# Normalised trunk block with attention, Hyena and differential attention branches, gated merge

A Trainium2 kernel in Tile, and a series of changes to it. Each change is traced through the code, then its result is given.

The kernel streams its weights as `NU` units of 128 by 2048 through three `raw` slots, and `split_half` turns each half into a high and a low F32R part for the matmuls. Trip i of the main loop evacuates earlier units, splits unit i + 1, loads unit i + 3, and, except in the last two trips, issues unit i's matmuls in two halves. Between those halves, from trip 3 on, `step` advances each of the generator queues `tasks["a"]` and `tasks["b"]` by one `yield`; a task that yielded "late" is advanced after the second half instead. Units below `i_conv` multiply by the unnormalised `xg` and are scaled by `rstd` afterwards, while later input units read the normalised `hT` that `t_norm` builds. Semaphores and slot waits follow from the order in which the code writes and reads tiles, so a value must be written earlier in that order than it is read.

## The inputs

The reference program's inputs, by name, type and shape:

~~~text
x: float32 [1, 256, 2048]
norm_g: float32 [1, 2048]
final_g: float32 [2048]
w_in: float32 [1, 2048, 24576]
merge_b: float32 [1, 3, 2048]
rel_bias: float32 [32, 32]
hy_conv: float32 [1, 3, 3072]
hy_w1: float32 [1, 33, 64]
hy_b1: float32 [1, 64]
hy_freq: float32 [1, 2, 64]
hy_w2: float32 [1, 64, 64]
hy_b2: float32 [1, 64]
hy_w3: float32 [1, 64, 4096]
hy_skip: float32 [1, 2, 1024]
diff_lam: float32 [1, 4, 64]
diff_g: float32 [1, 128]
w_proj: float32 [1, 3, 1024, 2048]
w_out: float32 [1, 2048, 2048]
~~~

## The kernel

This version passes the check below. Parts that the changes do not touch are left out, as marked.

~~~python
import math
from contextlib import ExitStack
import numpy as np
import concourse.bass as bass
import concourse.tile as tile
from concourse import mybir
from concourse._compat import with_exitstack
F32 = mybir.dt.float32
F32R = mybir.dt.float32r
AF = mybir.ActivationFunctionType
OP = mybir.AluOpType
S = 256
D = 2048
KT = 16
BW = 1024
HEADS = 8
NEG = 1e30
EPS = 1e-6
PSUM = bass.MemoryType.PSUM
DRAM = bass.MemoryType.DRAM
TWO_PI = 2.0 * math.pi
MAGIC = 12582912.0
# ... lines 23 to 25 left out
PI_CLAMP = 3.1415925
def _plan():
# ... lines 28 to 31 left out
    def a(kind, cols, n, src="w_in", **k):
        nk = 2048 // n
        for t in range(KT // nk):
            units.append(dict(kind=kind, lay="a", cols=cols, n=n, nk=nk, t=t, src=src,
                              last=(t == KT // nk - 1), **k))
# ... lines 37 to 58 left out
    for n in range(3):
        for dp in range(8):
            for j in range(2):
                b("merge", cols_m + n * D + (2 * dp + j) * 128, n=n, d=2 * dp + j)
            units.append(dict(kind="proj", lay="p", n=n, dp=dp))
    for ch in range(4):
        a("out", [ch * 512 + 128 * j for j in range(4)], 512, src="w_out", ch=ch)
    return units
UNITS = _plan()
NU = len(UNITS)
def _stream(w_in, w_proj, w_out):
    ws = np.empty((NU, 128, 2048), w_in.dtype)
    wi = w_in.reshape(KT, 128, -1)
    wo = w_out.reshape(KT, 128, -1)
    wp = w_proj.reshape(3, 8, 128, D)
    for i, u in enumerate(UNITS):
        if u["lay"] == "b":
            ws[i].reshape(128, KT, 128)[:] = wi[:, :, u["c"]:u["c"] + 128].transpose(1, 0, 2)
        elif u["lay"] == "a":
            src = wi if u["src"] == "w_in" else wo
            dst = ws[i].reshape(128, u["nk"], u["n"])
            for j, c in enumerate(u["cols"]):
                dst[:, :, 128 * j:128 * j + 128] = \
                    src[u["t"] * u["nk"]:(u["t"] + 1) * u["nk"], :, c:c + 128].transpose(1, 0, 2)
        else:
            dst = ws[i].reshape(128, 2, 8, 128)
            for j in range(2):
                c = (2 * u["dp"] + j) * 128
                dst[:, j] = wp[u["n"], :, :, c:c + 128].transpose(1, 0, 2)
    return ws
def _order():
    return np.concatenate([np.arange(0, S, 2), np.arange(1, S, 2)])
def _bucket(rel):
    rel = np.asarray(rel)
    nb, me = 16, 8
    n = np.abs(rel)
    nf = np.maximum(n, 1).astype(np.float64)
    large = me + np.floor(np.log(nf / me) / math.log(1024 / me) * (nb - me) + 1e-9).astype(np.int64)
    large = np.minimum(large, nb - 1)
    return (rel > 0) * nb + np.where(n < me, n, large)
def _constants():
# ... lines 100 to 117 left out
    L = S
# ... lines 119 to 129 left out
@with_exitstack
def trunk_kernel(ctx: ExitStack, tc: tile.TileContext, A, out, dbg=None):
    nc = tc.nc
    ctx.enter_context(tc.manual_schedule())
    base = ctx.enter_context(tc.tile_pool(name="base", bufs=1))
    psum = ctx.enter_context(tc.tile_pool(name="psum", bufs=1, space=PSUM))
    dram = ctx.enter_context(tc.tile_pool(name="dram", bufs=1, space=DRAM))
    phase = {}
    raw, hl, acc_of = {}, {}, {}
    def load(i):
        if i < NU:
            raw[i] = base.tile([128, 2048], F32, name=f"raw{i}", tag="raw", bufs=3)
            if i == 0:
                for h in range(2):
                    nc.scalar.dma_start(raw[i][:, 1024 * h:1024 * h + 1024], A["ws"][i][:, 1024 * h:1024 * h + 1024])
            else:
                nc.sync.dma_start(raw[i], A["ws"][i])
    def split_half(i, h):
        if i >= NU:
            return
        t = base.tile([128, 2, 1024], F32R, name=f"hl{i}_{h}", tag="hl", bufs=4)
        hl[i, h] = t
        src = raw[i][:, 1024 * h:1024 * h + 1024]
        nc.scalar.copy(t[:, 0], src)
        nc.vector.tensor_tensor(t[:, 1], src, t[:, 0].bitcast(F32), op=OP.subtract)
    def k1(name):
        return base.tile([128, 256], F32, name=name, tag="k1", bufs=8)
    def slab(name, shape, dt=F32):
        return base.tile(shape, dt, name=name, tag="slab", bufs=14)
    def k4(name, shape, dt=F32):
        return phase["ab"].tile(shape, dt, name=name, tag="k4", bufs=6)
    ab_ctx = ExitStack()
    phase["ab"] = ab_ctx.enter_context(tc.tile_pool(name="ab", bufs=1))
    ones = base.tile([128, 128], F32, name="ones")
    nc.vector.memset(ones, 1.0)
    eps = base.tile([128, 1], F32, name="eps")
    nc.vector.memset(eps, EPS)
    warm = base.tile([128, 1], F32, name="warm")
    norm_g = base.tile([128, KT], F32, name="norm_g")
    nc.scalar.dma_start(norm_g, A["norm_g"])
    xt = []
    for c in range(4):
        t = k4(f"xt{c}", [128, 4, 256])
        nc.sync.dma_start(t, A["xT"][:, 4 * c:4 * c + 4, :])
        xt.append(t)
        if c == 0:
            load(0)
    for i in (1, 2):
        load(i)
    nc.scalar.activation(warm, eps, AF.Sqrt)
    def const(name, shape, eng=None, tag=None):
        if tag:
            t = base.tile(shape, F32, name=name, tag="k1", bufs=8)
        else:
            t = base.tile(shape, F32, name=name)
        (eng or nc.gpsimd).dma_start(t, A[name])
        return t
    oh = slab("oh", [35, 768])
    nc.gpsimd.dma_start(oh, A["onehot"])
    tabl = const("tabl", [35, 32])
    wps = psum.tile([128, 128], F32, name="wps", tag="pa")
    def warm_up(n):
        for j in range(n):
            nc.tensor.matmul(wps, ones, ones, start=j == 0, stop=j == n - 1)
    warm_up(18)
    ps_strip = psum.tile([32, 2, 512], F32, name="ps_strip", tag="pb")
    for j in range(2):
        nc.tensor.matmul(ps_strip[:, j, 0:384], tabl, oh[:, 384 * j:384 * j + 384], start=True, stop=True)
    warm_up(10)
    sq = [k4(f"sq{j}", [128, 4, 256]) for j in range(2)]
    sq += [slab(f"sq{j}", [128, 4, 256]) for j in (2, 3)]
    for c in range(4):
        nc.gpsimd.tensor_tensor(sq[c], xt[c], xt[c], op=OP.mult)
    for c in (0, 2):
        nc.gpsimd.tensor_tensor(sq[c], sq[c], sq[c + 1], op=OP.add)
    w1 = const("w1", [33, 128], tag="k1")
    zT = const("zT", [33, 256], tag="k1")
    fparam = const("fparam", [128, 4])
    w2 = const("w2", [64, 128], tag="k1")
    dft = slab("dft", [128, 4, 128])
    nc.gpsimd.dma_start(dft, A["dft"])
    idft = const("idft", [128, 4, 128])
    ident = const("ident", [128, 128])
    convw = const("convw", [128, 24, 3])
    merge_b = const("merge_b", [128, 48])
    diff_g = const("diff_g", [128, 1])
    convraw = []
    for j in range(2):
        t = base.tile([128, 260], F32, name=f"convraw{j}")
        nc.vector.memset(t[:, 0:1], 0.0)
        nc.vector.memset(t[:, 258:260], 0.0)
        convraw.append(t)
    xg = []
    for c in range(4):
        for k in range(4):
            if k % 2 == 0:
                t = slab(f"xg{c}_{k}", [128, 2, 512], F32R)
                xg.append(t)
            g = norm_g[:, 4 * c + k:4 * c + k + 1]
            o = t[:, k % 2]
            nc.scalar.activation(o[:, 0:256], xt[c][:, k], AF.Copy, scale=g)
            nc.vector.scalar_tensor_tensor(o[:, 256:512], xt[c][:, k], g, o[:, 0:256].bitcast(F32),
                                           op0=OP.mult, op1=OP.subtract)
        if c < 2:
            split_half(0, c)
    hT = base.tile([128, KT, 512], F32R, name="hT")
    rstd = base.tile([128, 256], F32, name="rstd")
    def stats_sum():
        for a, b in ((sq[0], sq[2]), (sq[0][:, 0:2], sq[0][:, 2:4]), (sq[0][:, 0], sq[0][:, 1])):
            nc.vector.tensor_tensor(a, a, b, op=OP.add)
        return sq[0][:, 0]
    def stats_rstd(tot):
        pst = psum.tile([128, 256], F32, name="pst", tag="pa")
        nc.tensor.matmul(pst, ones, tot, start=True, stop=True)
        std = k1("std")
        nc.scalar.activation(std, pst, AF.Sqrt, scale=1.0 / D, bias=eps)
        nc.vector.reciprocal(rstd, std)
    def t_norm():
        t = {}
        for c in range(10):
            if c >= 2:
                j = c - 2
                hi, lo = hT[:, 2 * j:2 * j + 2, 0:256], hT[:, 2 * j:2 * j + 2, 256:512]
                nc.vector.tensor_tensor(lo, t[j], hi.bitcast(F32), op=OP.subtract)
            if 1 <= c < 9:
                j = c - 1
                nc.scalar.copy(hT[:, 2 * j:2 * j + 2, 0:256], t[j])
            if c < 8:
                t[c] = k4(f"hf{c}", [128, 2, 256])
                for k in range(2):
                    nc.vector.scalar_tensor_tensor(t[c][:, k], xt[c // 2][:, 2 * (c % 2) + k],
                                                   norm_g[:, 2 * c + k:2 * c + k + 1], rstd,
                                                   op0=OP.mult, op1=OP.mult)
            yield
    strips = dram.tile([32, 3, 256], F32, name="strips")
    def t_strips():
        st = k4("strip_sb", [32, 2, 384])
        nc.scalar.copy(st, ps_strip[:, :, 0:384])
        nc.gpsimd.dma_start(strips.rearrange("h s m -> h (s m)"), st.rearrange("h a m -> h (a m)"))
        yield
    hidHL = base.tile([128, 256], F32R, name="hidHL")
    dftHL = base.tile([128, 2, 4, 128], F32R, name="dftHL")
    idftHL = base.tile([128, 2, 4, 128], F32R, name="idftHL")
    def sine(ps, j, name):
        arg = k1(name + "a")
        nc.vector.tensor_scalar(arg, ps, fparam[:, 2 * j:2 * j + 1], fparam[:, 2 * j + 1:2 * j + 2],
                                op0=OP.add, op1=OP.mult)
        kk = k1(name + "k")
        nc.vector.tensor_scalar(kk, arg, 1.0 / TWO_PI, MAGIC, op0=OP.mult, op1=OP.add)
        nc.vector.tensor_scalar(kk, kk, MAGIC, None, op0=OP.subtract)
        for cst in (_C1, _C2, _C3):
            nc.vector.scalar_tensor_tensor(arg, kk, -cst, arg, op0=OP.mult, op1=OP.add)
        nc.vector.tensor_scalar(arg, arg, PI_CLAMP, -PI_CLAMP, op0=OP.min, op1=OP.max)
        o = k1(name + "s")
        nc.scalar.activation(o, arg, AF.Sin)
        return o
    def t_hidden():
        ps = psum.tile([128, 256], F32, name="ps_h1", tag="pb")
        nc.tensor.matmul(ps, w1, zT, start=True, stop=True)
        h1 = sine(ps, 0, "h1")
        yield
        ps = psum.tile([128, 256], F32, name="ps_h2", tag="pb")
        nc.tensor.matmul(ps, w2, h1[0:64], start=True, stop=True)
        h2 = sine(ps, 1, "h2")
        nc.scalar.copy(hidHL, h2)
        nc.vector.tensor_tensor(hidHL[64:128], h2[64:128], hidHL[64:128].bitcast(F32), op=OP.subtract)
        yield
        nc.scalar.copy(dftHL[:, 0], dft)
        nc.vector.tensor_tensor(dftHL[:, 1], dft, dftHL[:, 0].bitcast(F32), op=OP.subtract)
        nc.scalar.copy(idftHL[:, 0], idft)
        nc.vector.tensor_tensor(idftHL[:, 1], idft, idftHL[:, 0].bitcast(F32), op=OP.subtract)
        yield
    def mm3(o, lh, ll, rh, rl, start, stop):
        nc.tensor.matmul(o, lh, rh, start=start, stop=False)
        nc.tensor.matmul(o, lh, rl, start=False, stop=False)
        nc.tensor.matmul(o, ll, rh, start=False, stop=stop)
    def split2(x, nm):
        hi = slab(nm + "hi", [128, 2, 2, 256], F32R)
        lo = slab(nm + "lo", [128, 2, 2, 256], F32R)
        nc.scalar.copy(hi, x)
        nc.vector.tensor_tensor(lo, x, hi.bitcast(F32), op=OP.subtract)
        return hi, lo
    def forward(xh, xl, zname):
        ps = psum.tile([128, 2, 2, 256], F32, name="ps_f" + zname, tag="pb")
        for par in range(2):
            for f in range(2):
                mm3(ps[:, par, f], dftHL[:, 0, 2 * par + f], dftHL[:, 1, 2 * par + f],
                    xh(par, f), xl(par, f), True, True)
        ev = phase["ab"].tile([128, 2, 256], F32, name="ev" + zname, tag="ev", bufs=1)
        nc.scalar.copy(ev, ps[:, 0])
        z = k4(zname, [128, 2, 2, 256])
        nc.vector.tensor_tensor(z[:, :, 0], ev, ps[:, 1], op=OP.add)
        nc.vector.tensor_tensor(z[:, :, 1], ev, ps[:, 1], op=OP.subtract)
        return z
    decay = {}
    G = {}
    def filt_load(qd, o):
        w3 = k4(f"w3_{qd}_{o}", [128, 2, 256])
        nc.gpsimd.dma_start(w3, A["w3"][qd, o])
        sk = k1(f"sk{qd}_{o}")
        nc.gpsimd.dma_start(sk[0:1], A["skip"][o:o + 1, 256 * qd:256 * qd + 256])
        if o == 0:
            dc = phase["ab"].tile([128, 2, 256], F32, name=f"dc{qd}", tag="dc", bufs=1)
            nc.gpsimd.dma_start(dc, A["decay"][qd])
            decay[qd] = dc
        return w3, sk
    def t_filter(qd, o):
        w3, sk = filt_load(qd, o)
        yield
        sd = k4(f"sd{qd}_{o}", [128, 2, 256])
        nc.vector.tensor_tensor(sd[:, 0], w3[:, 0], w3[:, 1], op=OP.add)
        nc.vector.tensor_tensor(sd[:, 1], w3[:, 0], w3[:, 1], op=OP.subtract)
        wh = k4(f"wh{qd}_{o}", [128, 2, 512], F32R)
        sdf = sd.rearrange("p a b -> p (a b)")
        nc.scalar.copy(wh[:, 0], sdf)
        nc.vector.tensor_tensor(wh[:, 1], sdf, wh[:, 0].bitcast(F32), op=OP.subtract)
        yield
        ps = psum.tile([128, 2, 2, 256], F32, name=f"ps_ef{qd}_{o}", tag="pb")
        for tt in range(2):
            for j in range(2):
                nc.tensor.matmul(ps[:, tt], hidHL[:, 128 * tt:128 * tt + 128], wh[:, j],
                                 start=j == 0, stop=j == 1)
        ef = k4(f"ef{qd}_{o}", [128, 2, 2, 256])
        for tt in range(2):
            nc.vector.tensor_tensor(ef[:, tt], ps[:, tt],
                                    decay[qd][:, tt:tt + 1].to_broadcast([128, 2, 256]), op=OP.mult)
        nc.vector.tensor_tensor(ef[0:1, 0, 0], ef[0:1, 0, 0], sk[0:1], op=OP.add)
        efh, efl = split2(ef, f"ef{qd}_{o}")
        yield
        G[qd, o] = forward(lambda par, f: efh[:, par, f], lambda par, f: efl[:, par, f], f"G{qd}_{o}")
        yield
    U = {}
    def spectra(z, g, nm):
        p1 = z
        p2 = k4("p2" + nm, [128, 2, 2, 256])
        nc.vector.tensor_tensor(p2, z, g[:, ::-1], op=OP.mult)
        nc.vector.tensor_tensor(p1, z, g, op=OP.mult)
        yield
        nc.vector.tensor_tensor(p1[:, 0], p1[:, 0], p1[:, 1], op=OP.subtract)
        nc.vector.tensor_tensor(p1[:, 1], p2[:, 0], p2[:, 1], op=OP.add)
        nc.vector.tensor_tensor(p2[:, 0], p1[:, :, 0], p1[:, :, 1], op=OP.add)
        nc.vector.tensor_tensor(p2[:, 1], p1[:, :, 0], p1[:, :, 1], op=OP.subtract)
        yield
        return p2
    def t_hyena(qd):
        yield
        ps = psum.tile([128, 2, 2, 256], F32, name=f"ps_t{qd}", tag="pb")
        for s in range(2):
            for ct in range(2):
                for tt in range(2):
                    nc.tensor.transpose(ps[:, s, tt, 128 * ct:128 * ct + 128],
                                        U[qd, s, ct][:, 128 * tt:128 * tt + 128], ident)
        vh = k4(f"vh{qd}", [128, 2, 2, 256], F32R)
        nc.scalar.copy(vh[:, 0], ps[:, 0])
        nc.vector.tensor_tensor(vh[:, 1], ps[:, 0], vh[:, 0].bitcast(F32), op=OP.subtract)
        x1 = phase["ab"].tile([128, 2, 256], F32, name=f"x1_{qd}", tag="x1", bufs=1)
        nc.scalar.copy(x1, ps[:, 1])
        yield
        z = forward(lambda par, f: vh[:, 0, par], lambda par, f: vh[:, 1, par], f"Z{qd}_0")
        yield
        p = yield from spectra(z, G[qd, 0], f"{qd}_0")
        ph, pl = split2(p, f"p{qd}")
        yield
        ps = psum.tile([128, 2, 256], F32, name=f"ps_i{qd}", tag="pb")
        for par in range(2):
            for f in range(2):
                mm3(ps[:, par], idftHL[:, 0, 2 * par + f], idftHL[:, 1, 2 * par + f],
                    ph[:, par, f], pl[:, par, f], f == 0, f == 1)
        z1 = k4(f"z1_{qd}", [128, 2, 256])
        nc.vector.tensor_tensor(z1, x1, ps, op=OP.mult)
        zh = k4(f"zh{qd}", [128, 2, 2, 256], F32R)
        nc.scalar.copy(zh[:, 0], z1)
        nc.vector.tensor_tensor(zh[:, 1], z1, zh[:, 0].bitcast(F32), op=OP.subtract)
        yield
        yield from t_filter(qd, 1)
        z = forward(lambda par, f: zh[:, 0, par], lambda par, f: zh[:, 1, par], f"Z{qd}_1")
        yield
        p = yield from spectra(z, G[qd, 1], f"{qd}_1")
        ps = psum.tile([128, 2, 256], F32, name=f"ps_o{qd}", tag="pb")
        for ct in range(2):
            for par in range(2):
                for f in range(2):
                    nc.tensor.matmul(ps[:, ct, 128 * par:128 * par + 128],
                                     p[:, par, f, 128 * ct:128 * ct + 128], idft[:, 2 * par + f],
                                     start=f == 0, stop=f == 1)
        b = br[1][qd // 2][:, 2 * (qd % 2):2 * (qd % 2) + 2]
        nc.vector.tensor_tensor(b, ps, b, op=OP.mult)
        yield
    QK, V = {}, {}
# ... lines 419 to 421 left out
    ABIAS = {}
    def load_abias(h):
        t = phase["ab"].tile([128, 6, 128], F32, name=f"ab{h}", tag="ab", bufs=2)
        nc.gpsimd.dma_start(t[:, 0:3], toeplitz(h, 0, 3))
        nc.gpsimd.dma_start(t[:, 3:5], toeplitz(8 + h, 1, 2, 8 * 768))
        ABIAS[h] = t
    def t_attn_a(h):
# ... lines 429 to 431 left out
        lg = psum.tile([128, 2, 512], F32, name=f"lg{h}", tag="pa")
# ... lines 433 to 437 left out
        P = k4(f"P{h}", [128, 2, 512])
        mx = base.tile([128, 2], F32, name=f"mx{h}", tag="mx", bufs=2)
        sm = base.tile([128, 2], F32, name=f"sm{h}", tag="sm", bufs=2)
        for qt in range(2):
            if qt == 0:
                bias = ab[:, 1:5]
                shp = lambda x: x.rearrange("p (s j) -> p s j", j=128)
            else:
                bias = ab.rearrange("p (a b) j -> p a b j", a=2)[:, :, 0:2].rearrange("p a b j -> p a (b j)")
                shp = lambda x: x.rearrange("p (s j) -> p s j", j=256)
            nc.vector.tensor_tensor_reduce(out=shp(P[:, qt]), in0=shp(lg[:, qt]), in1=bias, scale=1.0,
                                           scalar=3e38, op0=OP.add, op1=OP.min,
                                           accum_out=mx[:, qt:qt + 1])
            nc.scalar.activation(P[:, qt], P[:, qt], AF.Exp, scale=-1.0, bias=mx[:, qt:qt + 1],
                                 accum_out=sm[:, qt:qt + 1])
        rc = base.tile([128, 2], F32, name=f"rc{h}", tag="rc", bufs=2)
# ... lines 454 to 459 left out
        pt = psum.tile([128, 8, 128], F32, name=f"pt{h}", tag="pa")
# ... lines 461 to 473 left out
        av = psum.tile([128, 2, 128], F32, name=f"av{h}", tag="pa")
# ... lines 475 to 484 left out
    CBIAS = {}
    def load_cbias(h):
        t = phase["c"].tile([128, 3, 128], F32, name=f"cb{h}", tag="cb", bufs=2)
        nc.gpsimd.dma_start(t, toeplitz(24 + h, 0, 3))
        CBIAS[h] = t
    nlam = base.tile([128, 1], F32, name="nlam")
    def lam_init():
        lamp = k1("lamp").rearrange("p (a d) -> p a d", a=4)
        nc.gpsimd.dma_start(lamp, bass.AP(tensor=A["lamp"].tensor, offset=A["lamp"].offset,
                                          ap=[[0, 128], [64, 4], [1, 64]]))
        pr = k1("lam_p")
        prv = pr[:, 0:128].rearrange("p (a d) -> p a d", a=2)
        lv = lamp.rearrange("p (a b) d -> p a b d", a=2)
        nc.vector.tensor_tensor(prv, lv[:, :, 0], lv[:, :, 1], op=OP.mult)
        e = base.tile([128, 2], F32, name="lam_e")
# ... lines 500 to 503 left out
    def t_attn_c(h):
        qk, v, cb = QK["c", h], V["c", h // 4], CBIAS[h]
        v0 = 128 * (h % 4)
        lg = psum.tile([128, 2, 2, 256], F32, name=f"clg{h}", tag="pa")
# ... lines 508 to 512 left out
        P = phase["c"].tile([128, 2, 2, 256], F32, name=f"cP{h}", tag="cP", bufs=1)
        mx = base.tile([128, 4], F32, name=f"cmx{h}", tag="cmx", bufs=2)
        sm = base.tile([128, 4], F32, name=f"csm{h}", tag="csm", bufs=2)
        for qt in range(2):
            bias = cb[:, 1 - qt:3 - qt].rearrange("p s j -> p (s j)")
            for m in range(2):
                j = 2 * qt + m
                nc.vector.tensor_tensor_reduce(out=P[:, qt, m], in0=lg[:, m, qt], in1=bias, scale=1.0,
                                               scalar=3e38, op0=OP.add, op1=OP.min,
                                               accum_out=mx[:, j:j + 1])
                nc.scalar.activation(P[:, qt, m], P[:, qt, m], AF.Exp, scale=-1.0, bias=mx[:, j:j + 1],
                                     accum_out=sm[:, j:j + 1])
        rc = base.tile([128, 2, 2], F32, name=f"crc{h}", tag="crc", bufs=2)
# ... lines 526 to 530 left out
                                           op0=OP.mult, op1=OP.add)
        if h + 2 < HEADS:
            load_cbias(h + 2)
        yield "late"
        pt = psum.tile([128, 2, 256], F32, name=f"cpt{h}", tag="pa")
        for kt in range(2):
            for qt in range(2):
                nc.tensor.transpose(pt[:, kt, 128 * qt:128 * qt + 128],
                                    P[:, qt, 0, 128 * kt:128 * kt + 128], ident)
        PT = phase["c"].tile([128, 2, 2, 256], F32R, name=f"cPT{h}", tag="cPT", bufs=1)
        nc.scalar.copy(PT[:, 0], pt)
        nc.vector.tensor_tensor(PT[:, 1], pt, PT[:, 0].bitcast(F32), op=OP.subtract)
        yield
        av = psum.tile([128, 2, 128], F32, name=f"cav{h}", tag="pa")
        avf = av.rearrange("p a i -> p (a i)")
        for kt in range(2):
            mm3(avf, v[0][:, kt, v0:v0 + 128], v[1][:, kt, v0:v0 + 128], PT[:, 0, kt], PT[:, 1, kt],
                kt == 0, kt == 1)
        nc.scalar.copy(CO["o"][:, h].rearrange("p (a i) -> p a i", a=2)[:, :, ::-1], av)
        yield
    CO = {}
    def t_cnorm():
        co = CO["o"]
        ms = base.tile([128, 16], F32, name="ms")
        ps = psum.tile([128, 16], F32, name="ps_ms", tag="pb")
        prev = None
        for hp in range(5):
            if prev is not None:
                for j in range(4):
                    c = 4 * (hp - 1) + j
                    nc.tensor.matmul(ps[:, c:c + 1], prev[:, j // 2, 128 * (j % 2):128 * (j % 2) + 128],
                                     ones[:, 0:1], start=True, stop=True)
            if hp < 4:
                prev = phase["c"].tile([128, 2, 256], F32, name=f"csq{hp}", tag="qkc", bufs=3)
                nc.scalar.activation(prev, co[:, 2 * hp:2 * hp + 2], AF.Square)
                yield
        nc.scalar.activation(ms, ps, AF.Sqrt, scale=1.0 / 128, bias=eps)
        nc.vector.reciprocal(ms, ms)
        nc.vector.tensor_scalar(ms, ms, 1.0 - (0.8 - 0.6 * math.exp(0.0)), None, op0=OP.mult)
        yield
        for j in range(2):
            pb = psum.tile([128, 8, 128], F32, name=f"ps_bc{j}", tag="pb")
            for c in range(8):
                cc = 8 * j + c
                nc.tensor.transpose(pb[:, c], ms[:, cc:cc + 1].to_broadcast([128, 128]), ident)
            b = br[2][j].rearrange("p h i -> p (h i)")
            cj = co[:, 4 * j:4 * j + 4].rearrange("p h i -> p (h i)")
            nc.vector.scalar_tensor_tensor(b, cj, diff_g, b, op0=OP.mult, op1=OP.mult)
            nc.vector.tensor_tensor(b, pb.rearrange("p c i -> p (c i)"), b, op=OP.mult)
            yield
    BHL = {}
    def t_bsplit(n, alloc):
        tiles = []
        for j in range(4):
            t = alloc(f"bhl{n}_{j}", [128, 2, 512], F32R)
            src = br[n][j // 2][:, 2 * (j % 2):2 * (j % 2) + 2]
            nc.scalar.copy(t[:, :, 0:256], src)
            nc.vector.tensor_tensor(t[:, :, 256:512], src, t[:, :, 0:256].bitcast(F32), op=OP.subtract)
            tiles.append(t)
            BHL[n] = tiles
            yield
    def slab2(name, shape, dt=F32):
        return phase["n"].tile(shape, dt, name=name, tag="slab2", bufs=6)
    br = [[], [], []]
    y = []
    yHL = []
    sg = {}
    xres = []
    fin = {}
    acc_a = {}
    def new_acc(i, j=0):
        t = psum.tile([128, 512], F32, name=f"acc{i}_{j}", tag="acc", bufs=4)
        return t
    def mm_unit(i, h, ms=(0, 1)):
        u = UNITS[i]
        t = hl[i, h]
        if u["lay"] in "bp":
            if u["lay"] == "p":
                acc = acc_of[i, h] = new_acc(i, h)
                ks, first, last = range(8), True, True
            else:
                if h == 0:
                    acc_of[i] = new_acc(i)
                acc = acc_of[i]
                ks, first, last = range(8 * h, 8 * h + 8), h == 0, h == 1
            for j, kt in enumerate(ks):
                if u["lay"] == "p":
                    m = BHL[u["n"]][kt // 2][:, kt % 2]
                elif i < i_conv:
                    m = xg[kt // 2][:, kt % 2]
                else:
                    m = hT[:, kt]
                nc.tensor.matmul(acc, t[:, 0, 128 * j:128 * j + 128], m,
                                 start=first and j == 0, stop=False)
                nc.tensor.matmul(acc[:, 0:256], t[:, 1, 128 * j:128 * j + 128], m[:, 0:256],
                                 start=False, stop=last and j == 7)
        else:
            n, nk = u["n"], u["nk"]
            if u["t"] == 0 and h == 0 and 0 in ms:
                acc_a["cur"] = [new_acc(i, m) for m in range(2)]
            acc = acc_a["cur"]
            for j in range(nk // 2):
                kt = u["t"] * nk + h * (nk // 2) + j
                src = yHL[kt // 2][:, kt % 2] if u["kind"] == "out" else hT[:, kt]
                wh, wl = t[:, 0, n * j:n * j + n], t[:, 1, n * j:n * j + n]
                for m in ms:
# ... lines 637 to 642 left out
    def half_b(acc, nm, scale=1.0):
        t = base.tile([128, 256], F32, name="eb" + nm, tag="eb", bufs=2)
        if scale == 1.0:
            nc.scalar.copy(t, acc[:, 256:512])
        else:
            nc.scalar.mul(t, acc[:, 256:512], scale)
        return t
    def summed(acc, nm, dst, scale=1.0):
        eb = half_b(acc, nm, scale)
        if scale == 1.0:
            nc.vector.tensor_tensor(dst, acc[:, 0:256], eb, op=OP.add)
        else:
            nc.vector.scalar_tensor_tensor(dst, acc[:, 0:256], scale, eb, op0=OP.mult, op1=OP.add)
# ... lines 656 to 658 left out
    def ev_gate(i, u):
        if u["i"] % 4 == 0:
            br[u["br"]].append(slab(f"br{u['br']}_{u['i']}", [128, 4, 256]))
        d = br[u["br"]][u["i"] // 4][:, u["i"] % 4]
        summed(acc_of[i], f"{i}", d)
        if i < i_conv:
            nc.vector.tensor_tensor(d, d, rstd, op=OP.mult)
        yield
        nc.scalar.activation(d, d, AF.Silu)
    def ev_conv(i, u):
# ... lines 669 to 687 left out
        if u["s"] == 1 and u["ct"] == 1:
            tasks["b"].append(t_hyena(u["qd"]))
            if u["qd"] < 3:
                tasks["b"].append(t_filter(u["qd"] + 1, 0))
    def ev_av(i, u):
        if not u["last"]:
            return
        acc = acc_of[i]
        if u["off"] == 0:
            V["a", u["pair"]] = v1, v2 = (slab(f"va{u['pair']}", [128, 2, 2, 256], F32R),
# ... lines 698 to 702 left out
            for m in range(2):
                nc.vector.tensor_tensor(v1[:, m, 1], acc[m][:, 0:256], v1[:, m, 0].bitcast(F32),
                                        op=OP.subtract)
        else:
            v2 = V["a", u["pair"]][1]
            nc.scalar.copy(v2[:, 0, 1], acc[0][:, 0:256])
            nc.vector.tensor_copy(v2[:, 1, 1], acc[1][:, 0:256])
    def ev_aqk(i, u):
# ... lines 711 to 713 left out
        qk, qk2 = QK["a", h]
        d = k1(f"qk{i}") if g == 0 else qk2[:, 2 * g - 2 + sd]
        if sd == 0:
            put_q(i, d, -1.0 / math.sqrt(128))
        else:
            summed(acc_of[i], f"{i}", d)
        yield
        if g == 0:
# ... lines 722 to 724 left out
        if g == 2 and sd == 1:
            tasks["a"].append(t_attn_a(h))
    def put_q(i, d, scale):
        rev = lambda x: x.rearrange("p (a i) -> p a i", a=2)[:, :, ::-1]
        p2 = lambda x: x.rearrange("p (a i) -> p a i", a=2)
        eb = half_b(acc_of[i], f"{i}", scale)
        nc.vector.scalar_tensor_tensor(rev(d), p2(acc_of[i][:, 0:256]), scale, p2(eb),
                                       op0=OP.mult, op1=OP.add)
    def ev_cv(i, u):
        if not u["last"]:
            return
        vh, vl = V["c", u["half"]] = [slab(f"cv{u['half']}_{j}", [128, 2, 512], F32R) for j in range(2)]
        acc = acc_of[i]
        for m in range(2):
            nc.scalar.copy(vh[:, m], acc[m])
            nc.vector.tensor_tensor(vl[:, m], acc[m], vh[:, m].bitcast(F32), op=OP.subtract)
            yield
    def ev_cqk(i, u):
        h = u["h"]
        t = k1(f"cqk{i}")
        lo, hi = slice(0, 64), slice(64, 128)
        if u["s"] == 0:
            qk = QK["c", h] = phase["c"].tile([128, 6, 256], F32R, name=f"qkc{h}", tag="qkc", bufs=3)
# ... lines 748 to 753 left out
            nc.vector.tensor_tensor(qk[lo, 1], t[hi], qk[hi, 1].bitcast(F32), op=OP.subtract)
        else:
            qk = QK["c", h]
            summed(acc_of[i], f"{i}", t)
            yield
            for m, r in enumerate((lo, hi)):
                nc.scalar.copy(qk[r, 2 + m], t[r])
            yield
            for m, r in enumerate((lo, hi)):
                nc.vector.tensor_tensor(qk[r, 4 + m], t[r], qk[r, 2 + m].bitcast(F32), op=OP.subtract)
            nc.scalar.copy(qk[hi, 2], t[lo])
            nc.scalar.copy(qk[lo, 3], t[hi])
            nc.scalar.copy(qk[hi, 4], qk[lo, 4].bitcast(F32))
            nc.scalar.copy(qk[lo, 5], qk[hi, 5].bitcast(F32))
            queued.append(("a", t_attn_c(h)))
            if h == HEADS - 1:
                queued.append(("a", t_cnorm()))
    def ev_merge(i, u):
        t = k1(f"mg{i}")
        summed(acc_of[i], f"{i}", t)
        yield
        s = k1(f"sg{i}")
        c = u["n"] * 16 + u["d"]
        nc.scalar.activation(s, t, AF.Sigmoid, bias=merge_b[:, c:c + 1])
        sg[u["n"], u["d"]] = s
    def ev_proj(i, u):
        n = u["n"]
        if n == 0 and u["dp"] % 2 == 0:
            y.append(slab(f"y{u['dp']}", [128, 4, 256]))
        for j in range(2):
            d = 2 * u["dp"] + j
            yd = y[d // 4][:, d % 4]
            t = k1(f"pj{i}_{j}")
            summed(acc_of[i, j], f"{i}_{j}", t)
            if n == 0:
                nc.vector.tensor_tensor(yd, t, sg[n, d], op=OP.mult)
            else:
                nc.vector.tensor_tensor(t, t, sg[n, d], op=OP.mult)
                nc.vector.tensor_tensor(yd, yd, t, op=OP.add)
            if n == 2:
                if d % 2 == 0:
                    yHL.append((slab2 if d < 4 else slab)(f"yhl{d}", [128, 2, 512], F32R))
                o = yHL[d // 2][:, d % 2]
                nc.scalar.copy(o[:, 0:256], yd)
                nc.vector.tensor_tensor(o[:, 256:512], yd, o[:, 0:256].bitcast(F32), op=OP.subtract)
            yield
    def add_out(i, ch, m):
        c = 512 * (ch % 2)
        x = xres[m][ch // 2][:, c:c + 512]
        nc.vector.tensor_tensor(x, acc_of[i][m], x, op=OP.add)
        nc.scalar.activation(fin["sq"], x, AF.Square, accum_out=fin["ss"][m][:, ch:ch + 1])
        nc.vector.tensor_tensor(x, x, fin["g"][ch // 2][:, c:c + 512], op=OP.mult)
    def ev_out(i, u):
        if not u["last"]:
            return
        for m in range(2):
            add_out(i, u["ch"], m)
            yield
    EV = dict(gate=ev_gate, conv=ev_conv, av=ev_av, aqk=ev_aqk, cv=ev_cv, cqk=ev_cqk,
              merge=ev_merge, proj=ev_proj, out=ev_out)
    def step(q):
        while tasks[q]:
            try:
                place[q] = next(tasks[q][0])
                return
            except StopIteration:
                tasks[q].pop(0)
        place[q] = None
    def drain(q):
        while tasks[q]:
            step(q)
    tasks["b"] += [t_strips(), t_hidden(), t_norm(), t_filter(0, 0)]
    first = {}
    for i, u in enumerate(UNITS):
        first.setdefault((u["kind"], u.get("br"), u.get("n") if u["kind"] in ("merge",) else None), i)
    i_conv = first["conv", None, None]
    i_cgate = first["gate", 2, None]
    i_c = first["cv", None, None]
    i_n = [first["merge", None, n] for n in range(3)]
    i_out = first["out", None, None]
    c_ctx, n_ctx = ExitStack(), ExitStack()
    for i in range(NU):
        if i == i_conv:
            load_abias(0)
            load_abias(1)
        if i == i_c:
# ... lines 840 to 842 left out
            phase["c"] = c_ctx.enter_context(tc.tile_pool(name="c", bufs=1))
            CO["o"] = phase["c"].tile([128, 8, 256], F32, name="co")
            for h in range(2):
                load_cbias(h)
            lam_init()
            tasks["b"].append(t_bsplit(0, slab))
        if i == i_n[0] + 18:
            drain("a")
            c_ctx.close()
            phase["n"] = n_ctx.enter_context(tc.tile_pool(name="n", bufs=1))
            tasks["b"].append(t_bsplit(1, slab2))
        if i == i_n[1] + 10:
            tasks["b"].append(t_bsplit(2, slab))
        if i == i_out:
            for m in range(2):
# ... lines 858 to 862 left out
                fin.setdefault("ss", []).append(base.tile([128, 4], F32, name=f"ss{m}"))
# ... lines 864 to 870 left out
            fin["sq"] = phase["n"].tile([128, 512], F32, name="fsq")
# ... lines 872 to 874 left out
        elif i < 5:
            evs = [2 * (i - 3), 2 * (i - 3) + 1]
        else:
            evs = [i - 1]
        evs = [EV[UNITS[e]["kind"]](e, UNITS[e]) for e in evs]
        for e in evs:
            next(e, None)
        split_half(i + 1, 0)
        for e in evs:
            next(e, None)
        split_half(i + 1, 1)
        for e in evs:
            for _ in e:
                pass
        load(i + 3)
        if i >= NU - 2:
            continue
        mm_unit(i, 0)
        if i == 2:
            stats_rstd(total_sq)
        late = [q for q in "ab" if place[q] == "late"]
        if i > 2:
            for q in "ab":
                if q not in late:
                    step(q)
        mm_unit(i, 1)
        for q in late:
            step(q)
        for q, t in queued:
            tasks[q].append(t)
        del queued[:]
        if i == 1:
            total_sq = stats_sum()
    for m in range(2):
        st = base.tile([128, 4], F32, name=f"st{m}")
# ... lines 910 to 935 left out
    n_ctx.close()
def _arrays(x, norm_g, final_g, w_in, merge_b, rel_bias, hy_conv, hy_w1, hy_b1, hy_freq, hy_w2, hy_b2,
            hy_w3, hy_skip, diff_lam, diff_g, w_proj, w_out):
    a = _constants()
# ... lines 940 to 959 left out
def kernel(**inputs):
# ... lines 961 to 965 left out
    for k, v in arrays.items():
        aps[k] = nc.dram_tensor(f"in_{k}", v.shape, mybir.dt.from_np(v.dtype), kind="ExternalInput").ap()
        feed[f"in_{k}"] = v
    o = nc.dram_tensor("out_0", (S, D), F32, kind="ExternalOutput").ap()
# ... lines 970 to 975 left out
~~~

## The check

Each version is built for the chip and then run in the instruction-level simulator with its race detector on. The run must end, and the outputs must be finite and agree with the reference within bounds. A version can fail by a data race (a PSUM bank conflict among them), a semaphore race, a deadlock, NaN or inf, wrong values, a read of memory that it has not written, or a refusal by the build. The simulator fills memory that was never written with NaN and refuses most reads of bytes that still belong to an earlier tile. Tile gives a tile its slot at its first write; tiles of one tag take their slots in the order in which the code first writes them, while other ready work may be reordered; a deadlock over slots is found when the kernel is built.

## Change 1, to the kernel above

~~~diff
--- before.py
+++ after.py
@@ -139,11 +139,10 @@
     def load(i):
         if i < NU:
             raw[i] = base.tile([128, 2048], F32, name=f"raw{i}", tag="raw", bufs=3)
-            if i == 0:
-                for h in range(2):
-                    nc.scalar.dma_start(raw[i][:, 1024 * h:1024 * h + 1024], A["ws"][i][:, 1024 * h:1024 * h + 1024])
-            else:
-                nc.sync.dma_start(raw[i], A["ws"][i])
+            n = 2 if i < 3 else 1
+            for h in range(n):
+                c = slice(2048 // n * h, 2048 // n * (h + 1))
+                nc.sync.dma_start(raw[i][:, c], A["ws"][i][:, c])
     def split_half(i, h):
         if i >= NU:
             return
@@ -167,13 +166,15 @@
     warm = base.tile([128, 1], F32, name="warm")
     norm_g = base.tile([128, KT], F32, name="norm_g")
     nc.scalar.dma_start(norm_g, A["norm_g"])
+    raw[0] = base.tile([128, 2048], F32, name="raw0", tag="raw", bufs=3)
     xt = []
     for c in range(4):
         t = k4(f"xt{c}", [128, 4, 256])
         nc.sync.dma_start(t, A["xT"][:, 4 * c:4 * c + 4, :])
         xt.append(t)
-        if c == 0:
-            load(0)
+        if c in (0, 2):
+            h = slice(512 * c, 512 * c + 1024)
+            nc.sync.dma_start(raw[0][:, h], A["ws"][0][:, h])
     for i in (1, 2):
         load(i)
     nc.scalar.activation(warm, eps, AF.Sqrt)
@@ -195,7 +196,7 @@
     ps_strip = psum.tile([32, 2, 512], F32, name="ps_strip", tag="pb")
     for j in range(2):
         nc.tensor.matmul(ps_strip[:, j, 0:384], tabl, oh[:, 384 * j:384 * j + 384], start=True, stop=True)
-    warm_up(10)
+    warm_up(4)
     sq = [k4(f"sq{j}", [128, 4, 256]) for j in range(2)]
     sq += [slab(f"sq{j}", [128, 4, 256]) for j in (2, 3)]
     for c in range(4):
@@ -230,8 +231,8 @@
             nc.scalar.activation(o[:, 0:256], xt[c][:, k], AF.Copy, scale=g)
             nc.vector.scalar_tensor_tensor(o[:, 256:512], xt[c][:, k], g, o[:, 0:256].bitcast(F32),
                                            op0=OP.mult, op1=OP.subtract)
-        if c < 2:
-            split_half(0, c)
+        if c % 2 == 0:
+            split_half(0, c // 2)
     hT = base.tile([128, KT, 512], F32R, name="hT")
     rstd = base.tile([128, 256], F32, name="rstd")
     def stats_sum():
@@ -280,17 +281,18 @@
         for cst in (_C1, _C2, _C3):
             nc.vector.scalar_tensor_tensor(arg, kk, -cst, arg, op0=OP.mult, op1=OP.add)
         nc.vector.tensor_scalar(arg, arg, PI_CLAMP, -PI_CLAMP, op0=OP.min, op1=OP.max)
+        yield
         o = k1(name + "s")
         nc.scalar.activation(o, arg, AF.Sin)
         return o
     def t_hidden():
         ps = psum.tile([128, 256], F32, name="ps_h1", tag="pb")
         nc.tensor.matmul(ps, w1, zT, start=True, stop=True)
-        h1 = sine(ps, 0, "h1")
+        h1 = yield from sine(ps, 0, "h1")
         yield
         ps = psum.tile([128, 256], F32, name="ps_h2", tag="pb")
         nc.tensor.matmul(ps, w2, h1[0:64], start=True, stop=True)
-        h2 = sine(ps, 1, "h2")
+        h2 = yield from sine(ps, 1, "h2")
         nc.scalar.copy(hidHL, h2)
         nc.vector.tensor_tensor(hidHL[64:128], h2[64:128], hidHL[64:128].bitcast(F32), op=OP.subtract)
         yield
@@ -355,7 +357,7 @@
                                     decay[qd][:, tt:tt + 1].to_broadcast([128, 2, 256]), op=OP.mult)
         nc.vector.tensor_tensor(ef[0:1, 0, 0], ef[0:1, 0, 0], sk[0:1], op=OP.add)
         efh, efl = split2(ef, f"ef{qd}_{o}")
-        yield
+        yield "late"
         G[qd, o] = forward(lambda par, f: efh[:, par, f], lambda par, f: efl[:, par, f], f"G{qd}_{o}")
         yield
     U = {}
@@ -540,7 +542,7 @@
         PT = phase["c"].tile([128, 2, 2, 256], F32R, name=f"cPT{h}", tag="cPT", bufs=1)
         nc.scalar.copy(PT[:, 0], pt)
         nc.vector.tensor_tensor(PT[:, 1], pt, PT[:, 0].bitcast(F32), op=OP.subtract)
-        yield
+        yield "late"
         av = psum.tile([128, 2, 128], F32, name=f"cav{h}", tag="pa")
         avf = av.rearrange("p a i -> p (a i)")
         for kt in range(2):
@@ -769,17 +771,20 @@
             if h == HEADS - 1:
                 queued.append(("a", t_cnorm()))
     def ev_merge(i, u):
-        t = k1(f"mg{i}")
-        summed(acc_of[i], f"{i}", t)
-        yield
-        s = k1(f"sg{i}")
-        c = u["n"] * 16 + u["d"]
-        nc.scalar.activation(s, t, AF.Sigmoid, bias=merge_b[:, c:c + 1])
-        sg[u["n"], u["d"]] = s
+        sg[u["n"], u["d"]] = k1(f"mg{i}")
+        summed(acc_of[i], f"{i}", sg[u["n"], u["d"]])
+        yield
+        if u["n"]:
+            sigmoid(u["n"], u["d"])
+    def sigmoid(n, d):
+        nc.scalar.activation(sg[n, d], sg[n, d], AF.Sigmoid, bias=merge_b[:, 16 * n + d:16 * n + d + 1])
     def ev_proj(i, u):
         n = u["n"]
         if n == 0 and u["dp"] % 2 == 0:
             y.append(slab(f"y{u['dp']}", [128, 4, 256]))
+        if n == 0:
+            for j in range(2):
+                sigmoid(n, 2 * u["dp"] + j)
         for j in range(2):
             d = 2 * u["dp"] + j
             yd = y[d // 4][:, d % 4]
@@ -822,7 +827,7 @@
     def drain(q):
         while tasks[q]:
             step(q)
-    tasks["b"] += [t_strips(), t_hidden(), t_norm(), t_filter(0, 0)]
+    tasks["b"] += [t_strips(), t_norm(), t_hidden(), t_filter(0, 0)]
     first = {}
     for i, u in enumerate(UNITS):
         first.setdefault((u["kind"], u.get("br"), u.get("n") if u["kind"] in ("merge",) else None), i)
~~~

The change issues the first weight loads in halves on nc.sync, adds yields to sine, runs t_norm before t_hidden, marks two yields "late", and applies the merge sigmoid in place, for n = 0 inside ev_proj. Two things are to be checked: whether t_norm finishes hT before the first conv unit's mm_unit reads it, and whether each sg[0, d] keeps its k1 slot and passes through sigmoid once before its multiply.

`step` takes one `yield` of queue b per trip, starting at trip 3. `t_strips` has one `yield` and uses trip 3, so `t_norm` runs its pass `c` at trip 4 + c. Block j of `hT` gets its high columns at c = j + 1 and its low columns at c = j + 2; block 7 is complete at c = 9, trip 13. `ev_gate` fills two slabs of four per branch, eight units, and its `if i < i_conv` parts branches 0 and 1 from the branch starting at `i_cgate`, so `i_conv` is 16; it cannot be smaller, since the kernel above passes and its `t_norm` ends in trip 16. Every block is written at least three trips before `mm_unit(16, 0)`. The yields added to `sine` fall after `t_norm`.

`ev_merge` writes `sg[0, d]` through `summed` and then skips `if u["n"]:`. `ev_proj` calls `sigmoid` once for each of its two d, in place and with bias column 16n + d, before the loop that multiplies. A k1 slot is released only after its tile's last accessor, here that multiply. One pair plus its two `pj` tiles needs four of eight slots.

Verdict: it passes the check.

Result: the version passed the check.

## Change 2, to the kernel above

~~~diff
--- before.py
+++ after.py
@@ -139,11 +139,7 @@
     def load(i):
         if i < NU:
             raw[i] = base.tile([128, 2048], F32, name=f"raw{i}", tag="raw", bufs=3)
-            if i == 0:
-                for h in range(2):
-                    nc.scalar.dma_start(raw[i][:, 1024 * h:1024 * h + 1024], A["ws"][i][:, 1024 * h:1024 * h + 1024])
-            else:
-                nc.sync.dma_start(raw[i], A["ws"][i])
+            nc.sync.dma_start(raw[i], A["ws"][i])
     def split_half(i, h):
         if i >= NU:
             return
@@ -167,6 +163,7 @@
     warm = base.tile([128, 1], F32, name="warm")
     norm_g = base.tile([128, KT], F32, name="norm_g")
     nc.scalar.dma_start(norm_g, A["norm_g"])
+    raw[0] = base.tile([128, 2048], F32, name="raw0", tag="raw", bufs=3)
     xt = []
     for c in range(4):
         t = k4(f"xt{c}", [128, 4, 256])
@@ -195,7 +192,7 @@
     ps_strip = psum.tile([32, 2, 512], F32, name="ps_strip", tag="pb")
     for j in range(2):
         nc.tensor.matmul(ps_strip[:, j, 0:384], tabl, oh[:, 384 * j:384 * j + 384], start=True, stop=True)
-    warm_up(10)
+    warm_up(4)
     sq = [k4(f"sq{j}", [128, 4, 256]) for j in range(2)]
     sq += [slab(f"sq{j}", [128, 4, 256]) for j in (2, 3)]
     for c in range(4):
@@ -280,17 +277,18 @@
         for cst in (_C1, _C2, _C3):
             nc.vector.scalar_tensor_tensor(arg, kk, -cst, arg, op0=OP.mult, op1=OP.add)
         nc.vector.tensor_scalar(arg, arg, PI_CLAMP, -PI_CLAMP, op0=OP.min, op1=OP.max)
+        yield
         o = k1(name + "s")
         nc.scalar.activation(o, arg, AF.Sin)
         return o
     def t_hidden():
         ps = psum.tile([128, 256], F32, name="ps_h1", tag="pb")
         nc.tensor.matmul(ps, w1, zT, start=True, stop=True)
-        h1 = sine(ps, 0, "h1")
+        h1 = yield from sine(ps, 0, "h1")
         yield
         ps = psum.tile([128, 256], F32, name="ps_h2", tag="pb")
         nc.tensor.matmul(ps, w2, h1[0:64], start=True, stop=True)
-        h2 = sine(ps, 1, "h2")
+        h2 = yield from sine(ps, 1, "h2")
         nc.scalar.copy(hidHL, h2)
         nc.vector.tensor_tensor(hidHL[64:128], h2[64:128], hidHL[64:128].bitcast(F32), op=OP.subtract)
         yield
@@ -355,7 +353,7 @@
                                     decay[qd][:, tt:tt + 1].to_broadcast([128, 2, 256]), op=OP.mult)
         nc.vector.tensor_tensor(ef[0:1, 0, 0], ef[0:1, 0, 0], sk[0:1], op=OP.add)
         efh, efl = split2(ef, f"ef{qd}_{o}")
-        yield
+        yield "late"
         G[qd, o] = forward(lambda par, f: efh[:, par, f], lambda par, f: efl[:, par, f], f"G{qd}_{o}")
         yield
     U = {}
@@ -540,7 +538,7 @@
         PT = phase["c"].tile([128, 2, 2, 256], F32R, name=f"cPT{h}", tag="cPT", bufs=1)
         nc.scalar.copy(PT[:, 0], pt)
         nc.vector.tensor_tensor(PT[:, 1], pt, PT[:, 0].bitcast(F32), op=OP.subtract)
-        yield
+        yield "late"
         av = psum.tile([128, 2, 128], F32, name=f"cav{h}", tag="pa")
         avf = av.rearrange("p a i -> p (a i)")
         for kt in range(2):
@@ -822,7 +820,7 @@
     def drain(q):
         while tasks[q]:
             step(q)
-    tasks["b"] += [t_strips(), t_hidden(), t_norm(), t_filter(0, 0)]
+    tasks["b"] += [t_strips(), t_norm(), t_hidden(), t_filter(0, 0)]
     first = {}
     for i, u in enumerate(UNITS):
         first.setdefault((u["kind"], u.get("br"), u.get("n") if u["kind"] in ("merge",) else None), i)
~~~

The change loads every weight unit whole on nc.sync, allocates an extra raw0 tile before load(0), shortens a warm-up, adds yields to sine, marks two yields "late", and runs t_norm before t_hidden. Two things are to be checked: whether the raw0 tile that load(0) replaces leaves three raw slots usable, and whether hT and hidHL are written before mm_unit and t_filter read them.

The added line `raw[0] = base.tile(...)` only creates a tile. In the xt loop `load(0)` runs at c = 0, binds `raw[0]` to a new tile and writes that one whole on `nc.sync`. A tile gets its slot at its first write, and the earlier tile never has one, so it takes none of the three. The written tiles are units 0, 1 and 2. `load(3)` comes in trip 0, after both `split_half(0, c)` calls of the `xg` loop, the last readers of unit 0. Three slots serve the stream.

Queue b gives trip 3 to `t_strips` and trips 4 to 13 to the ten passes of `t_norm`; c = 9 finishes block 7 of `hT`. Two gate branches of eight units precede `i_conv`, as the `i < i_conv` test in `ev_gate` and the separate `i_cgate` show, so the first `mm_unit` read of `hT` is in trip 16.

`t_hidden` now has five yields, trips 14 to 18, and writes `hidHL` in trip 17. `t_filter(0, 0)` starts in trip 19 and multiplies by `hidHL` in trip 21.

Verdict: it passes the check.

Result: the version passed the check.

## Change 3, on top of change 1

~~~diff
--- before.py
+++ after.py
@@ -782,9 +782,6 @@
         n = u["n"]
         if n == 0 and u["dp"] % 2 == 0:
             y.append(slab(f"y{u['dp']}", [128, 4, 256]))
-        if n == 0:
-            for j in range(2):
-                sigmoid(n, 2 * u["dp"] + j)
         for j in range(2):
             d = 2 * u["dp"] + j
             yd = y[d // 4][:, d % 4]
@@ -827,7 +824,7 @@
     def drain(q):
         while tasks[q]:
             step(q)
-    tasks["b"] += [t_strips(), t_norm(), t_hidden(), t_filter(0, 0)]
+    tasks["b"] += [t_strips(), t_hidden(), t_norm(), t_filter(0, 0)]
     first = {}
     for i, u in enumerate(UNITS):
         first.setdefault((u["kind"], u.get("br"), u.get("n") if u["kind"] in ("merge",) else None), i)
~~~

The change removes the two sigmoid calls that ev_proj makes for n = 0 and puts t_hidden ahead of t_norm in the starting list of tasks["b"]. Two things are to be checked: whether each sg[0, d] holds the sigmoid of its biased sum when ev_proj multiplies by it, and whether t_norm has written every block of hT before the first conv unit's mm_unit reads that block.

`ev_merge` writes `sg[0, d]` through `summed`, yields, and calls `sigmoid` only under `if u["n"]:`, which is false for n = 0. With the lines in `ev_proj` gone, nothing applies the sigmoid or the bias, and `yd` becomes `t` times a raw sum. That is a wrong value, but `_plan` appends the merge and proj units after the conv units, so the second place is met first.

`t_strips` takes trip 3. `t_hidden` has three yields of its own and one from each `sine`, five in all, trips 4 to 8. `t_norm` thus runs pass c at trip 9 + c. Two gate branches of eight units lie below `i_conv`, as the `i < i_conv` test in `ev_gate` and `i_cgate` show, so the first conv unit is 16.

In trip 16 the step between the halves is c = 7: low columns of block 5, high columns of block 6. `mm_unit(16, 1)` then reads kt 8 to 15. At kt = 12, block 6, `m = hT[:, kt]` spans 512 columns, and 256 to 512 are written only at c = 8, trip 17. The matmul reads bytes nobody has written.

Verdict: it reads memory that it has not written, or goes out of bounds.

Result: the version read memory that it had not written, or went out of bounds.

~~~text
RuntimeError: Attempt to read data for sbuf tensor hT_205 (id: 45) accessed memory that's partially uninitialized
~~~

## Change 4, on top of change 2

~~~diff
--- before.py
+++ after.py
@@ -169,8 +169,9 @@
         t = k4(f"xt{c}", [128, 4, 256])
         nc.sync.dma_start(t, A["xT"][:, 4 * c:4 * c + 4, :])
         xt.append(t)
-        if c == 0:
-            load(0)
+        if c in (0, 2):
+            h = slice(512 * c, 512 * c + 1024)
+            nc.sync.dma_start(raw[0][:, h], A["ws"][0][:, h])
     for i in (1, 2):
         load(i)
     nc.scalar.activation(warm, eps, AF.Sqrt)
@@ -820,7 +821,7 @@
     def drain(q):
         while tasks[q]:
             step(q)
-    tasks["b"] += [t_strips(), t_norm(), t_hidden(), t_filter(0, 0)]
+    tasks["b"] += [t_strips(), t_hidden(), t_norm(), t_filter(0, 0)]
     first = {}
     for i, u in enumerate(UNITS):
         first.setdefault((u["kind"], u.get("br"), u.get("n") if u["kind"] in ("merge",) else None), i)
~~~

The change replaces load(0) with two nc.sync half transfers into the raw[0] tile allocated earlier, issued after xt0 and xt2, and puts t_hidden ahead of t_norm in tasks["b"]. Two things are to be checked: whether t_norm has written every block of hT before the first conv unit's mm_unit reads that block, and whether both halves of raw[0] are written before split_half reads them.

Queue b advances one `yield` per trip from trip 3, which goes to `t_strips`. `t_hidden` follows with five yields, its own three and one inside each `sine`, in trips 4 to 8. `t_norm` therefore runs pass c at trip 9 + c and ends block 7 of `hT` at c = 9, trip 18. `ev_gate` gives a branch eight units, and its `if i < i_conv`, with `i_cgate` marking branch 2, puts two branches before conv, so `i_conv` is 16. `mm_unit(16, 0)` needs blocks 0 to 3, complete by trip 14. The step that follows is c = 7, which leaves the low columns of block 6 and all of block 7 unwritten. `mm_unit(16, 1)` reaches kt = 12 and reads all 512 columns of `hT[:, 12]`. The write of columns 256 to 512 comes in trip 17, later in code order, so the matmul has nothing to wait for.

`raw[0]` gets columns 0 to 1024 after xt0 and 1024 to 2048 after xt2. Both `split_half(0, c)` calls stand in the later `xg` loop and wait for their half. That place holds; the read of `hT` does not.

Verdict: it reads memory that it has not written, or goes out of bounds.

Result: the version read memory that it had not written, or went out of bounds.

~~~text
RuntimeError: Attempt to read data for sbuf tensor hT_203 (id: 45) accessed memory that's partially uninitialized
~~~
